# A change to a kernel

A Trainium2 kernel in Tile. Each change is traced through the code before it is run; then its result is given, and at the end why.

## The inputs

From the reference program:

~~~python
D_MODEL = 1024
BATCH = 1
SEQ = 256
DEPTH = 2
DEEPNORM_ALPHA = (2 * DEPTH) ** 0.25
DEEPNORM_BETA = (8 * DEPTH) ** -0.25
LN_EPS = 1e-5
RMS_EPS = 1e-6
NUM_BUCKETS = 32
REL_MAX_DIST = 2048
REL_HEADS = 4
GDN_HEADS = 6
GDN_DK = 128
GDN_DV = 128
GDN_CONV = 4
GDN_CHUNK = 64
GDN_QK = GDN_HEADS * GDN_DK
GDN_V = GDN_HEADS * GDN_DV
SWA_CONFIGS = ((128, 1), (512, 4), (2048, 16))
SWA_GROUPS = len(SWA_CONFIGS)
SWA_HEADS = 4
SWA_HEAD_DIM = 64
SWA_BLOCK = 128
SWA_QKV = SWA_GROUPS * SWA_HEADS * SWA_HEAD_DIM
SWA_OUT = SWA_HEADS * SWA_HEAD_DIM
DIFF_HEADS = 4
DIFF_HEAD_DIM = 64
DIFF_QK = DIFF_HEADS * 2 * DIFF_HEAD_DIM
DIFF_V = DIFF_HEADS * 2 * DIFF_HEAD_DIM
Q_BLOCK = 128
GLA_HEADS = 4
GLA_DK = 64
GLA_DV = 128
GLA_GATE_RANK = 16
GLA_GATE_TAU = 16.0
GLA_CHUNK = 64
GLA_QK = GLA_HEADS * GLA_DK
GLA_V = GLA_HEADS * GLA_DV
D_FF = 2816
FFN_CONV = 3
EVEN_SIZES = (GDN_QK, GDN_QK, GDN_V, GDN_V, GDN_HEADS, GDN_HEADS, SWA_QKV, SWA_QKV, SWA_QKV)
N_MIXERS = 2
def setup_inputs(seed=0):
    out = dict(first_inputs(seed))
    for name, value in second_inputs(seed + 1).items():
        if name != "x":
            out[name + "_2"] = value
    return out
def setup_inputs(seed=0):
    import zlib
    import numpy as np
    out = dict(_drawn_inputs(seed))
    spreads = {}
    factors = {'gdn_norm_w': 3.852,
     'diff_lambda': 3.701,
     'diff_norm_w': 2.851,
     'gla_b_gate': 3.303,
     'gla_norm_w': 3.129,
     'ffn_conv_b': 2.767,
     'ret_gn_g_2': 8.0,
     'router_b_2': 4.097}
    for name, (base, spread) in spreads.items():
        noise = np.random.default_rng([zlib.crc32(name.encode()), seed]).standard_normal(out[name].shape)
        drawn = base * np.exp(spread * noise) if base else spread * noise
        out[name] = jnp.asarray(drawn.astype(out[name].dtype))
    for name, factor in factors.items():
        out[name] = (out[name] * factor).astype(out[name].dtype)
    return out
~~~

## The kernel

This version passes the check below. Parts that the changes do not touch are left out, as marked.

~~~python
import math
from contextlib import ExitStack, contextmanager
import numpy as np
import concourse.bass as bass
import concourse.tile as tile
from concourse import mybir
F32 = mybir.dt.float32
F32R = mybir.dt.float32r
I32 = mybir.dt.int32
U8 = mybir.dt.uint8
AF = mybir.ActivationFunctionType
ALU = mybir.AluOpType
# ... lines 13 to 15 left out
P = 128
S = 256
NT = S // P
D = 1024
KD = D // P
# ... lines 21 to 27 left out
SWA_H = 4
GRP = 3
RET_H = 8
N_EXP = 16
# ... lines 32 to 34 left out
def _consts():
# ... lines 36 to 67 left out
    off, cols, pos = {}, [], 0
# ... lines 69 to 81 left out
    ln = 255 - np.arange(384)
# ... lines 83 to 90 left out
    def __init__(self, gen, slot, ready=None, done=None):
        self.gen, self.slot, self.ready, self.done = gen, slot, ready, done
class Net:
    AHEAD_L = 5
    AHEAD_S = 2
    def __init__(self, ctx, tc, T, log=None):
# ... lines 97 to 105 left out
        self.wp = e(tc.tile_pool(name="wp", bufs=6))
# ... lines 107 to 110 left out
        self.wq = self.lnlast = None
        self.n = 0
        self.flip = 0
# ... lines 114 to 120 left out
        nc.gpsimd.affine_select(
            self.ident, self.ident, pattern=[[-1, P]], compare_op=ALU.not_equal,
            fill=1.0, base=0, channel_multiplier=1,
# ... lines 124 to 150 left out
    def drive(self, filler=None, chains=(), per=1):
        pend, active = list(chains), []
        alive = filler is not None
        def fill(n):
# ... lines 155 to 205 left out
    def bank(self):
        return self.pmm.tile([P, 512], F32, tag="mm", name=self.nm("ps"))
# ... lines 208 to 234 left out
    def cols(self, pool, src, n, m, tag):
        nc = self.nc
        ps = self.bank()
# ... lines 238 to 246 left out
    def wload(self, src, shape, ring="w"):
        i = self.li
        self.li += 1
        if self.rec:
            self.loads.append((src.tensor.name, src.offset, [list(a) for a in src.ap], shape, ring))
        if self.rec:
            self._loads_to(i)
        elif self.wq is None:
            self._loads_to(i + self.AHEAD_L)
        return i
    def _loads_to(self, i):
        while self.lnext <= min(i, len(self.loads) - 1):
            name, off, ap, shape, ring = self.loads[self.lnext]
            if ring == "wq" and self.wq is None:
                break
            n = int(np.prod(shape[1:]))
            pool = self.wp if ring == "w" else self.wq
            t = pool.tile([P, 2048], F32, tag="w", name=self.nm("w"))
            v = t[:, :n]
            if len(shape) == 3:
                v = v.rearrange("p (a b) -> p a b", a=shape[1])
            self.nc.sync.dma_start(v, bass.AP(tensor=self.byname[name], offset=off, ap=ap))
            self.ltile[self.lnext] = v
            self.lnext += 1
    def wtile(self, i):
        return self.ltile[i]
# ... lines 273 to 279 left out
    def _splits_to(self, last, j):
        if not self.rec:
            last = min(last, next(e for e in self.ends if e > j) - 1)
# ... lines 283 to 305 left out
        mm = self.nc.tensor.matmul
        mm(ps, lh, rh, start=first, stop=False)
        mm(ps, lh, rl, start=False, stop=False)
        mm(ps, ll, rh, start=False, stop=last)
# ... lines 310 to 313 left out
    def build_xT(self, xn, cols=None, fill=None):
# ... lines 315 to 339 left out
    def affine(self, out, in_, cols, k, on_act):
        a, b = cols[0][:, k : k + 1], cols[1][:, k : k + 1]
        if on_act:
            self.nc.scalar.activation(out, in_, AF.Identity, scale=a, bias=b)
        else:
            self.nc.vector.tensor_scalar(out, in_, a, b, op0=ALU.mult, op1=ALU.add)
    def projT(self, piece, cut, x, post):
        xh, xl = x
        ps = self.bank()[:, :S]
        wh, wl = self.wsplit(piece, cut)
        ps = ps[: wh.shape[2]]
# ... lines 351 to 386 left out
    def outproj(self, wd, ys, acc, n):
        last = []
# ... lines 389 to 414 left out
    def outproj_ln(self, wd, ys, x, gate=None):
        with self.tc.tile_pool(name=self.nm("op"), bufs=1) as op, self.psum_phase(acc=4, x=1) as self.pc:
            if gate is not None:
                gate = self.ada_gate(op, gate)
            acc = self.newacc()
            self.drive(self.outproj(wd, ys, acc, len(ys)))
            self.ln(op.tile([P, NT, D], F32, name=self.nm("lnt")), x, acc, gate)
# ... lines 422 to 428 left out
        ps = self.bank()
# ... lines 430 to 433 left out
        tt = self.nc.vector.tensor_tensor
# ... lines 435 to 453 left out
    def ln(self, tmp, x, acc, gate=None):
        nc = self.nc
        mvs, rss = [], []
        for t in range(NT):
            r = tmp[:, t, :]
            st = self.sm.tile([P, 2, 6], F32, tag="lnst", name=self.nm("lnst"))
            mv = self.sm.tile([P, 2], F32, tag="lnmv", name=self.nm("lnmv"))
            rs = self.sm.tile([P, 2], F32, tag="lnrs", name=self.nm("lnrs"))
            for h in range(2):
                sl = slice(h * 512, h * 512 + 512)
                a = acc[t][h]
                if gate is not None:
                    nc.vector.tensor_tensor(r[:, sl], a, gate[:, sl], op=ALU.mult)
                    a = r[:, sl]
                nc.vector.scalar_tensor_tensor(r[:, sl], x[:, t, sl], ALPHA, a, op0=ALU.mult, op1=ALU.add)
                nc.vector.bn_stats(st[:, h, :], r[:, sl])
            nc.vector.bn_aggr(mv, st)
            nc.gpsimd.tensor_scalar(rs[:, 0:1], mv[:, 1:2], LN_EPS, None, op0=ALU.add)
            self.rsqrt(rs[:, 0:1], rs[:, 0:1], 1)
            nc.gpsimd.tensor_scalar(rs[:, 1:2], mv[:, 0:1], rs[:, 0:1], -1.0, op0=ALU.mult, op1=ALU.mult)
            mvs.append(mv)
            rss.append(rs)
        for t in range(NT):
            r, mv, rs = tmp[:, t, :], mvs[t], rss[t]
            a = nc.scalar.activation(x[:, t, :512], r[:, :512], AF.Identity, scale=rs[:, 0:1], bias=rs[:, 1:2])
            b = nc.vector.tensor_scalar(x[:, t, 512:], r[:, 512:], mv[:, 0:1], rs[:, 0:1],
                                        op0=ALU.subtract, op1=ALU.mult)
        self.lnlast = (a.ins, b.ins)
# ... lines 482 to 491 left out
    def silu2(self, out, y, tmp):
        self.nc.scalar.activation(tmp, y, AF.Tanh, scale=0.5)
        self.nc.vector.scalar_tensor_tensor(out, tmp, 1.0, y, op0=ALU.add, op1=ALU.mult)
    def ffn(self, layer, xn, x):
# ... lines 496 to 499 left out
        with self.tc.tile_pool(name=self.nm("ffn"), bufs=2) as fp, self.psum_phase(acc=4, x=1) as self.pc:
            acc = self.newacc()
# ... lines 502 to 504 left out
            cw = fp.tile([P, 4, n2], F32, name="ffcw", bufs=1)
# ... lines 506 to 523 left out
            def work():
                pend = []
                for f in range(NFF):
                    if f % 2 == 0:
                        ws = [self.wload(wup[:, :, s, f * P : f * P + 2 * P], [P, KD, 2 * P]) for s in range(2)]
                        wd = self.wload(wdn[:, f : f + 2, :], [P, 2, D])
# ... lines 530 to 538 left out
    def rel_tiles(self, pool):
# ... lines 540 to 542 left out
        oh, line = tmp[:32, :384], tmp[:SWA_H, 384:]
# ... lines 544 to 549 left out
        nc.gpsimd.affine_select(anti, anti, pattern=[[1, P]], compare_op=ALU.not_equal,
                                fill=1.0, base=-(P - 1), channel_multiplier=1)
        yield
        ps = self.bank()
# ... lines 554 to 557 left out
        base = dl[:, :]
# ... lines 559 to 585 left out
    def even_mixer(self, x, n_ada=0):
# ... lines 587 to 591 left out
        with tc.tile_pool(name="em", bufs=2) as gp, self.psum_phase(c0=2, c1=2, x=1) as self.pc:
# ... lines 593 to 633 left out
            def swa_qk(i, b0):
                tl = (qb, kb)[i]
                w = self.wload(win[:, :, o_qb + i * 768 + b0 * P : o_qb + i * 768 + b0 * P + 2 * P],
                               [P, KD, 2 * P])
# ... lines 638 to 641 left out
            def swa_v(g):
                w = self.wload(win[:, :, o_qb + 1536 + g * 256 : o_qb + 1536 + g * 256 + 256], [P, KD, 256])
# ... lines 644 to 648 left out
            def swa_unit(h, t, last):
# ... lines 650 to 659 left out
                for g in range(GRP):
                    blk, po = (g * SWA_H + h) // 2, (h % 2) * 64
# ... lines 662 to 665 left out
                    nc.tensor.matmul(ps[:, o : o + nk], qb[po : po + 64, blk, t * P : t * P + P],
                                     kb[po : po + 64, blk, :nk], start=True, stop=True)
# ... lines 668 to 670 left out
                    elif t == 1 and g == 1:
# ... lines 672 to 675 left out
                    elif t == 1 and g == 2:
# ... lines 677 to 683 left out
                po = self.cb("x")
                for j in range(nb):
                    g, kt = j // (t + 1), j % (t + 1)
                    nc.tensor.matmul(po[:, :64], pT[:, j, :], vb[:, kt, g, h * 64 : h * 64 + 64],
                                     start=j == 0, stop=j == nb - 1)
                nc.vector.tensor_scalar(on_b[:, t, h * 64 : h * 64 + 64], po[:, :64], r, None, op0=ALU.mult)
                yield
                if last:
# ... lines 692 to 723 left out
            for h in range(H):
                chains.append(Chain(lambda h=h: self.gdn_head(gp, h, s3, gs), f"c{h % 2}",
                                    lambda h=h: ("qkv", h) in fl, ("gdn", h)))
            for h in range(SWA_H):
                for t in range(NT):
                    chains.append(Chain(lambda h=h, t=t: swa_unit(h, t, h == SWA_H - 1 and t == 1), "x",
                                        lambda: "swa" in fl))
            for hp in range(0, H, 2):
                chains.append(Chain(lambda hp=hp: pair_end(hp), "f",
# ... lines 733 to 738 left out
    def gdn_scalars(self, mp, o_b, gs):
# ... lines 740 to 743 left out
        w = self.wload(gs["win"][:, :, o_b : o_b + 2 * H], [P, KD, 2 * H])
        z = mp.tile([P, NT, 2 * H], F32, name="gz", bufs=1)
        ab = mp.tile([P, 2 * H], F32, name="alb", bufs=1)
        for i, n in enumerate(("gdn_a_log", "gdn_dt_bias")):
            r = self.lp.tile([P, D], F32, tag="row", bufs=1, name=self.nm("alr"))
# ... lines 749 to 756 left out
        gs["cw"] = self.cols(mp, [(0, 4, T["gdn_conv_w"][0].rearrange("j (b c) -> b j c", c=P))], 18, 4, "gcw")
# ... lines 758 to 763 left out
        nc.scalar.activation(u, u, AF.Exp, scale=-1.0)
        nc.scalar.activation(u, u, AF.Ln, bias=1.0)
        nc.vector.scalar_tensor_tensor(u, z, 0.0, u, op0=ALU.max, op1=ALU.add)
        nc.scalar.activation(beta, u[:, :, :H], AF.Exp, scale=-1.0)
# ... lines 768 to 771 left out
        ps = self.bank()
# ... lines 773 to 789 left out
    def gdn_head(self, gp, h, s3, gs):
        nc = self.nc
        tt, stt, ts = nc.vector.tensor_tensor, nc.vector.scalar_tensor_tensor, nc.vector.tensor_scalar
        mm = nc.tensor.matmul
        c = gs["c"]
        self.flags.add(("go", h))
        bank = lambda: self.cb(f"c{h % 2}")
        if h % 2 == 0:
            gs["on", h] = (gp.tile([P, NT, 2 * P], F32, tag="gon", name=self.nm("gon")),
                           self.sm.tile([P, NT, 2], F32, tag="goss", name=self.nm("goss")))
        on, ss = gs["on", h - h % 2]
        pqk = bank()
        pv = bank()
# ... lines 803 to 817 left out
        for t in range(NT):
            ts(kq[:, 2 * t, :], pqk[:, (2 + t) * P : (3 + t) * P], rn[:, 2 + t : 3 + t], None, op0=ALU.mult)
            ts(kq[:, 2 * t + 1, :], pqk[:, t * P : t * P + P], rn[:, t : t + 1], float(P) ** -0.5,
# ... lines 821 to 824 left out
        pT = bank()
# ... lines 826 to 831 left out
        for t in range(NT):
            ts(vb[:, t, :], pv[:, t * P : t * P + P], gs["hb"][:, t, h : h + 1], None, op0=ALU.mult)
        yield
        pT2 = bank()
        for t in range(NT):
            mm(pT2[:, (1 + t) * P : (2 + t) * P], gs["g"][:, t, h : h + 1].to_broadcast([P, P]), c["U"],
# ... lines 838 to 845 left out
        nc.scalar.activation(dd[:, 0], dd[:, 0], AF.Exp, scale=-1.0)
# ... lines 847 to 849 left out
        pk = bank()
# ... lines 851 to 861 left out
        ps = bank()
# ... lines 863 to 867 left out
        nc.gpsimd.tensor_copy(dt.rearrange("p t a b -> p (t a) b"),
                              self.ident[:, None, :].to_broadcast([P, 2 * NT, P]))
        mask = lambda lv: mk[:, lv : lv + 1, :].to_broadcast([P, NT, 2 * P])
        nc.vector.copy_predicated(df, mask(0), na.rearrange("p t a b -> p t (a b)"))
        yield
        for lv in range(1, 7):
            ps = bank()
# ... lines 875 to 879 left out
            ps = bank()
# ... lines 881 to 890 left out
        pd = bank()
# ... lines 892 to 896 left out
        pe = bank()
# ... lines 898 to 900 left out
        pd = bank()
# ... lines 902 to 904 left out
        pe = bank()
        mm(pe[:, :P], dt[:, 1, 1, :], vb[:, 1, :], start=True, stop=True)
        self.copy(dl[:, 1, :], pe[:, :P])
        po = bank()
        mm(po[:, :P], qk[:, 0, :], dl[:, 0, :], start=True, stop=True)
        yield
        jk = gp.tile([P, P], F32, tag="gjk", name=self.nm("gjk"), bufs=1)
        mm(po[:, P : 2 * P], kqT[:, 4, :], st, start=True, stop=False)
        mm(po[:, P : 2 * P], qk[:, 1, :], dl[:, 1, :], start=False, stop=True)
        for t in range(NT):
            src = po[:, t * P : t * P + P]
# ... lines 916 to 918 left out
    def rms_gate(self, pool, on, ss, nw, n, gate, ys):
# ... lines 920 to 925 left out
        for t in range(NT):
# ... lines 927 to 930 left out
            if gate is not None:
                nc.gpsimd.tensor_tensor(on[:, t, :], on[:, t, :], gate[:, t, :], op=ALU.mult)
# ... lines 933 to 935 left out
    def odd_mixer(self, x, xn, n_ada=0):
# ... lines 937 to 939 left out
        tt, stt = nc.vector.tensor_tensor, nc.vector.scalar_tensor_tensor
        mm = nc.tensor.matmul
        act = nc.scalar.activation
        with tc.tile_pool(name="om", bufs=2) as op, self.psum_phase(d0=1, d1=1, g=3) as self.pc:
            one = lambda shape, nm, dt=F32: op.tile(shape, dt, name=nm, bufs=1)
# ... lines 945 to 948 left out
            self.ln_fix(oo.rearrange("p a t c -> p a (t c)"), xn, 0, 0, 1)
# ... lines 950 to 983 left out
            def gate_proj():
                w = self.wload(win[:, :, 3072:3088], [P, KD, 16])
# ... lines 986 to 989 left out
            def pT(off, dst, scale, flag, b0=0):
                for b in (b0,):
                    w = self.wload(win[:, :, off + b * P : off + b * P + 256], [P, KD, 256])
                    for j in range(2):
                        def post(ps, b=b, j=j):
# ... lines 995 to 997 left out
                            elif scale == 1.0:
                                self.copy(dst[:, b + j, :], ps)
                            else:
                                act(dst[:, b + j, :], ps, AF.Copy, scale=scale)
                            if b + j == dst.shape[1] - 1:
                                fl.add(flag)
                        yield from self.projT(w, lambda v, j=j: v[:, :, j * P : j * P + P], x, post)
            def pN(off, dst, flag, post1, b0):
                for b in (b0,):
                    w = self.wload(win[:, :, off + b * 256 : off + b * 256 + 256], [P, KD, 256])
# ... lines 1008 to 1016 left out
            def gla():
# ... lines 1018 to 1025 left out
                act(uf, uf, AF.Exp, scale=-1.0)
# ... lines 1027 to 1044 left out
                def decay(lv):
# ... lines 1046 to 1049 left out
                    tt(o, v, v[:, :, 0:1, s - 1 : s].to_broadcast([P, 4 * (64 >> lv), 2, s]), op=ALU.subtract)
                    act(dl, dl, AF.Abs)
                    act(dl, dl, AF.Exp, scale=-1.0)
# ... lines 1053 to 1059 left out
                for lv in range(6, -2, -1):
# ... lines 1061 to 1063 left out
                    elif lv == 0:
# ... lines 1065 to 1068 left out
                    for n in range(4):
                        for e in range(2):
                            po = e * 64
                            mm(pa[e][:, n * P : n * P + P], ke[po : po + 64, n, :], qe[po : po + 64, n, :],
                               start=True, stop=True)
                    for e in range(2):
                        nc.vector.copy_predicated(aT[:, e], m[:, None, :].to_broadcast([P, 4, P]),
# ... lines 1076 to 1081 left out
                for b in range(2):
                    act(ke[:, b, :], bv[:, b, 0, :], AF.Exp, scale=-1.0, bias=bv[:, b, 0, P - 1 : P])
# ... lines 1084 to 1094 left out
                for h in range(4):
                    po = (h % 2) * 64
                    mm(ps[po : po + 64, (h // 2) * P : (h // 2) * P + P], kn[:, h // 2, po : po + 64],
# ... lines 1098 to 1119 left out
            def diff_unit(h, t):
# ... lines 1121 to 1127 left out
                stt(sc, ps[:, : 2 * nk].rearrange("p (j k) -> p j k", j=2), 0.125,
                    self.rel[:, h : h + 1, 256 - nk :].to_broadcast([P, 2, nk]), op0=ALU.mult, op1=ALU.add)
# ... lines 1130 to 1153 left out
            def r_post(d, ps):
                self.silu2(d, ps, d)
# ... lines 1156 to 1169 left out
            for h in range(4):
                for t in range(NT):
                    chains.append(Chain(lambda h=h, t=t: diff_unit(h, t), f"d{t}",
                                        lambda: {"dfq", "dfk", "dfv"} <= fl, ("df", h, t)))
            chains.append(Chain(lambda: self.rms_gate(op, onc, ssc, dnw, 4, None, ysc), "f",
# ... lines 1175 to 1177 left out
    def ada_init(self):
        nc, T = self.nc, self.T
        cc = self.cols(self.const, [(0, 1, T["c_2"].rearrange("o (b j c) -> (o b) j c", c=P, j=1))],
                       KD, 1, "adacc").rearrange("p m n -> p (m n)")
        th = self.sm.tile([P, KD], F32, tag="adath", name="adath", bufs=1)
        self.silu2(th, cc, th)
        nc.vector.tensor_scalar(cc, th, 0.5, None, op0=ALU.mult)
        ab = T["ada_b_2"].rearrange("i j (b m c) -> (i j b) m c", c=P, m=1)
        self.adac = self.cols(self.const, [(0, 1, ab)], 96, 1, "adac").rearrange("p m (i b) -> p (m i) b", b=24)
# ... lines 1187 to 1190 left out
    def ada(self, n):
# ... lines 1192 to 1199 left out
        for _ in range(min(n, len(self.adaq))):
            i, c = self.adaq.pop(0)
            w = self.T["ada_w_2"][i // 2, i % 2].rearrange("(k p) c -> p k c", p=P)
            wi = self.wload(w[:, :, c * 256 : c * 256 + 256], [P, KD, 256])
            wt = self.wtile(wi)
            ps = self.bank()
            for k in range(KD):
                q = (k % 4) * 32
                nc.tensor.matmul(ps[q : q + 32, :256], self.adas[:, k : k + 1].to_broadcast([P, 32]),
                                 wt[:, k, :], start=k < 4, stop=k >= 4, tile_position=(0, q))
# ... lines 1210 to 1219 left out
    def ada_gate(self, pool, i):
        g = pool.tile([P, D], F32, tag="adag", bufs=1, name=self.nm("adag"))
        return self.ada_gate_to(g, i)
    def ada_gate_to(self, g, i):
        for a in range(2):
            ps = self.bank()
            for b in range(4):
                self.nc.tensor.matmul(ps[:, b * P : b * P + P],
                                      self.adac[:, i, 16 + 4 * a + b : 17 + 4 * a + b].to_broadcast([P, P]),
                                      self.ident, start=True, stop=True)
            self.copy(g[:, a * 512 : a * 512 + 512], ps)
        return g
    def sb_attention(self, x, xn):
# ... lines 1233 to 1235 left out
        mm, act = nc.tensor.matmul, nc.scalar.activation
        tt, stt = nc.vector.tensor_tensor, nc.vector.scalar_tensor_tensor
        ys = [None] * 8
        with tc.tile_pool(name="sb", bufs=2) as sp, self.psum_phase(z0=2, z1=2, o=1) as self.pc:
            one = lambda shape, nm: sp.tile(shape, F32, name=nm, bufs=1)
            c = self.cload(sp, "TriN", "negones")
            self.ln_fix(one([P, NT, D], "sbfix"), xn, 0, 1, 1)
            msk = one([P, 384], "sbm")
            nc.vector.memset(msk, 0.0)
            for o in (0, 256):
                nc.gpsimd.affine_select(msk[:, o : o + P], msk[:, o : o + P], pattern=[[1, P]],
                                        compare_op=ALU.is_gt, fill=-BIG, base=0, channel_multiplier=-1)
            self.lnset()
            qT, kT, v = one([P, 8, S], "sbq"), one([P, 8, S], "sbk"), one([P, NT, D], "sbv")
            def qk(i, b0):
                dst = (qT, kT)[i]
                w = self.wload(win[:, :, i * D + b0 * P : i * D + b0 * P + 256], [P, KD, 256])
                for b in (b0, b0 + 1):
                    def post(ps, b=b):
                        if i == 0:
                            act(dst[:, b, :], ps, AF.Copy, scale=0.125)
# ... lines 1257 to 1260 left out
            def vp(j):
                w = self.wload(win[:, :, 2 * D + j * 256 : 2 * D + j * 256 + 256], [P, KD, 256])
# ... lines 1263 to 1267 left out
            def pair(b):
# ... lines 1269 to 1275 left out
                for e in range(2):
# ... lines 1277 to 1280 left out
                    act(u, u, AF.Exp, scale=-1.0)
                    act(u, u, AF.Ln, bias=1.0)
                    stt(u, zm, 0.0, u, op0=ALU.max, op1=ALU.add)
                    sps.append(u)
                    zms.append(zm)
# ... lines 1286 to 1295 left out
                po = self.cb("o")
                for a in range(3):
                    for e in range(2):
                        h = 2 * b + e
                        kt, q = ((0, 0), (0, 1), (1, 1))[a]
                        mm(po[e * 64 : e * 64 + 64, q * P : q * P + P], v[:, kt, h * 64 : h * 64 + 64],
                           sps[e][:, (kt + q) * P : (kt + q + 1) * P], start=a < 2, stop=a != 1)
                y = ys[b] = self.newyT()
                self.hilo(y[0], y[1], po[:, :S])
# ... lines 1305 to 1312 left out
    def rot_tables(self, pool):
        nc, T = self.nc, self.T
        ts, stt, act = nc.vector.tensor_scalar, nc.vector.scalar_tensor_tensor, nc.scalar.activation
# ... lines 1316 to 1324 left out
        ts(ang, ang, fr, None, op0=ALU.mult)
        def reduce(out, a, mul, add, unit):
            ts(k, a, mul, add, op0=ALU.mult, op1=ALU.add)
            ts(k, k, M, None, op0=ALU.add)
            ts(k, k, -M, unit, op0=ALU.add, op1=ALU.mult)
# ... lines 1330 to 1334 left out
        for nmt, sh in (("rotc", 0.25), ("rots", 0.0)):
            o = new(nmt)
            reduce(o, ang, 1.0 / TP, sh, 1.0)
            if sh:
                ts(o, o, 0.5 * math.pi, None, op0=ALU.add)
            ts(o, o, 3.1415925, -3.1415925, op0=ALU.min, op1=ALU.max)
            res.append(o)
# ... lines 1342 to 1346 left out
    def retention(self, x, xn):
# ... lines 1348 to 1350 left out
        mm, tt, ts = nc.tensor.matmul, nc.vector.tensor_tensor, nc.vector.tensor_scalar
        ys = [None] * 16
        with tc.tile_pool(name="rt", bufs=2) as rp, self.psum_phase(r=2, o=3) as self.pc:
            self.drive(self.rot_tables(rp))
            cs, sn = self.rot
            self.ln_fix(rp.tile([P, NT, D], F32, name="rtfix", bufs=1), xn, 1, 0, 1)
            dec = [self.cload(rp, f"DEC{h}")[f"DEC{h}"] for h in range(RET_H)]
            st = {}
            def proj_qk(hp):
                for i in range(2):
                    w = self.wload(win[:, :, i * D + hp * P : i * D + hp * P + 256], [P, KD, 256])
# ... lines 1362 to 1376 left out
            def proj_vg(hp, i):
# ... lines 1378 to 1381 left out
                for b in range(2):
                    w = self.wload(win[:, :, (2 + 2 * i) * D + hp * 256 + b * 256 : (2 + 2 * i) * D + hp * 256 + b * 256 + 256],
                                   [P, KD, 256])
                    def post(t, ps, b=b):
# ... lines 1386 to 1388 left out
                        else:
                            self.silu2(d, ps, d)
# ... lines 1391 to 1394 left out
            def pair(hp):
# ... lines 1396 to 1404 left out
                for e in range(2):
# ... lines 1406 to 1408 left out
                    sc.append(s)
# ... lines 1410 to 1412 left out
                for e in range(2):
                    po = self.cb("o")
                    pos.append(po)
                    for kt, t in ((0, 0), (0, 1), (1, 1)):
                        mm(po[:, t * 256 : t * 256 + 256], sc[e][:, (kt + t) * P : (kt + t + 1) * P],
                           v[:, kt, e * 256 : e * 256 + 256], start=kt == 0, stop=kt == t)
                    for t in range(NT):
                        bs = self.sm.tile([P, 6], F32, tag="rbs", name=self.nm("rbs"))
                        nc.vector.bn_stats(bs, po[:, t * 256 : t * 256 + 256])
# ... lines 1422 to 1424 left out
                ts(rs, mv[:, :, 1], LN_EPS, None, op0=ALU.add)
# ... lines 1426 to 1430 left out
                for e in range(2):
                    for t in range(NT):
                        i = 2 * e + t
                        sl = slice(e * 256, e * 256 + 256)
                        ts(on[:, t, sl], pos[e][:, t * 256 : t * 256 + 256], mv[:, i, 0:1], rs[:, i : i + 1],
# ... lines 1436 to 1443 left out
            for hp in range(0, RET_H, 2):
                items.append((None if hp < 4 else (lambda hp=hp: ("rt", hp - 4) in fl), lambda hp=hp: proj_qk(hp)))
                items.append((None if hp < 4 else (lambda hp=hp: ("rt", hp - 4) in fl), lambda hp=hp: proj_vg(hp, 0)))
                items.append((None if hp < 4 else (lambda hp=hp: ("rt", hp - 4) in fl), lambda hp=hp: proj_vg(hp, 1)))
# ... lines 1448 to 1452 left out
    def router(self, mp, hT):
        nc, T = self.nc, self.T
        tt, stt, ts = nc.vector.tensor_tensor, nc.vector.scalar_tensor_tensor, nc.vector.tensor_scalar
        red = nc.vector.tensor_reduce
        mm = nc.tensor.matmul
        E = N_EXP
        new = lambda n, *s: mp.tile([P, NT, *s], F32, tag="r_" + n, name=self.nm("r" + n), bufs=1)
        rw, rb, cst = self.moe_c
        ps = self.bank()
        for k in range(KD):
            q = (k % 4) * 32
            mm(ps[q : q + 32, :S], rw[:, k, :], hT[:, k, :], start=k < 4, stop=k >= 4, tile_position=(0, q))
        lT = mp.tile([P, S], F32, tag="r_lT", name=self.nm("rlT"), bufs=1)
        nc.vector.tensor_copy(lT, ps[:, :S])
        ps = self.bank()
# ... lines 1468 to 1470 left out
        tt(lg, ps[:, : NT * E].rearrange("p (t e) -> p t e", t=NT), rb[:, None, :].to_broadcast([P, NT, E]), op=ALU.add)
        bc = lambda v, n: v.to_broadcast([P, NT, n])
        mx, pr, sm = new("mx", 1), new("pr", E), new("sm", 1)
        red(mx, lg, axis=AX.X, op=ALU.max)
        tt(pr, lg, bc(mx, E), op=ALU.subtract)
        nc.scalar.activation(pr, pr, AF.Exp)
        red(sm, pr, axis=AX.X, op=ALU.add)
        nc.vector.reciprocal(sm, sm)
        tt(pr, pr, bc(sm, E), op=ALU.mult)
# ... lines 1480 to 1488 left out
        tt(m2, m2, lx, op=ALU.max)
        tt(m1, m1, m2, op=ALU.add)
        def first_max(v, n, rk):
# ... lines 1492 to 1494 left out
            tt(oh, oh, rk[:, None, :].to_broadcast([P, NT, n]), op=ALU.mult)
            red(r, oh, axis=AX.X, op=ALU.max)
            tt(oh, oh, bc(r, n), op=ALU.is_equal)
            return m, oh
        _, og = first_max(m1, 4, cst["rk4"])
        ts(og, og, -1.0, BIG, op0=ALU.add, op1=ALU.mult)
        lm = lg.rearrange("p t (g c) -> p t g c", c=4)
        for t in range(NT):
            tt(lm[:, t], lm[:, t], og[:, t, :, None].to_broadcast([P, 4, 4]), op=ALU.add)
# ... lines 1504 to 1510 left out
        tt(w2, v2, m1v, op=ALU.subtract)
        nc.scalar.activation(ex, w2, AF.Exp)
        ts(w1, ex, 1.0, None, op0=ALU.add)
        nc.vector.reciprocal(w1, w1)
        tt(w2, ex, w1, op=ALU.mult)
        comb = new("comb", E)
        tt(comb, sel, bc(w1, E), op=ALU.mult)
        for t in range(NT):
            stt(comb[:, t, :], o2[:, t, :], w2[:, t, :], comb[:, t, :], op0=ALU.mult, op1=ALU.add)
        tt(sel, sel, o2, op=ALU.add)
        ps = self.bank()
# ... lines 1522 to 1526 left out
        slot = new("slot", E)
        stt(slot, ps[:, : 2 * E].rearrange("p (t e) -> p t e", t=NT), 1000.0, sel, op0=ALU.add, op1=ALU.mult)
        ts(slot, slot, -1000.0, None, op0=ALU.add)
# ... lines 1530 to 1533 left out
        for r in range(3):
            ts(ex8[:, r, :], cnt, 64.0 * (r + 1), None, op0=ALU.is_gt)
        tt(ex8[:, 0, :], ex8[:, 0, :], ex8[:, 1, :], op=ALU.add)
        tt(ex8[:, 0, :], ex8[:, 0, :], ex8[:, 2, :], op=ALU.add)
        nc.vector.tensor_copy(exi, ex8[:, 0, :])
        return slot, comb, exi
    def moe_consts(self, pool):
        T, nc = self.T, self.nc
        rw = pool.tile([P, KD, 32], F32, name="rw")
        nc.gpsimd.memset(rw, 0.0)
        nc.gpsimd.dma_start(rw[:, :, :N_EXP], T["router_w_2"].rearrange("(k p) e -> p k e", p=P))
        rb = pool.tile([P, N_EXP], F32, name="rbias")
        src = T["router_b_2"]
        nc.gpsimd.dma_start(rb, bass.AP(tensor=src.tensor, offset=src.offset, ap=[[0, P], [1, N_EXP]]))
        cst = self.cload(pool, "iota64", "rk16", "rk4", "sel16")
        cst.update(self.cload(pool, "Lst"))
        cst["ones"] = self.ones
        self.moe_c = rw, rb, cst
    def moe(self, layer, xn, out=None):
        nc, T, tc = self.nc, self.T, self.tc
        tt, stt, ts = nc.vector.tensor_tensor, nc.vector.scalar_tensor_tensor, nc.vector.tensor_scalar
        mm = nc.tensor.matmul
        ia = 2 * layer + 1
        scale, shift = self.adac[:, ia, 8:16], self.adac[:, ia, :8]
        cols = self.ln_cols(1, layer, 0, ia)
        cst = self.moe_c[2]
        wg = T["moe_w_gate_2"][layer].rearrange("e (k p) f -> e p k f", p=P)
        wu = T["moe_w_up_2"][layer].rearrange("e (k p) f -> e p k f", p=P)
        wd = T["moe_w_down_2"][layer].rearrange("e (k p) d -> e p k d", p=P)
        NP = N_EXP // 2
# ... lines 1564 to 1582 stand in the diff
                for b in range(0, KD, 4):
                    ps = self.bank()
                    for j in range(4):
                        nc.tensor.transpose(ps[:, j * P : j * P + P], xn[:, t, (b + j) * P : (b + j + 1) * P],
                                            self.ident)
                    for j in range(4):
                        self.affine(hT[:, b + j, t * P : t * P + P], ps[:, j * P : j * P + P], cols, b + j, j % 2)
            xh, xl = big("T1", [P, NT, D], F32R), big("T2", [P, NT, D], F32R)
            nc.scalar.activation(xh, xn, AF.Copy)
            nc.gpsimd.tensor_tensor(xl, xn, xh.bitcast(F32), op=ALU.subtract)
# ... lines 1593 to 1614 stand in the diff
                ps = self.bank()
                for pr in range(NP):
                    for t in range(NT):
                        mm(ps[:, 16 * pr : 16 * pr + 16], pf[:, t, pr * P : pr * P + P].bitcast(F32), comb[:, t, :],
                           start=t == 0, stop=t == 1)
                for e in range(2):
                    sl = slice(64 * e, 64 * e + 64)
                    ts(cwt[sl], ps[sl, e : 128 : 18], 0.5, None, op0=ALU.mult)
                for pr in range(0, NP, 2):
                    ps = self.bank()
                    for j in range(2):
                        for t in range(NT):
# ... lines 1627 to 1682 stand in the diff
                    pef = pe.rearrange("p t e s -> p t (e s)")
                    for a in range(2):
                        ps = self.bank()
                        for k in range(4):
                            for t in range(NT):
# ... lines 1688 to 1695 stand in the diff
                    for e in range(2):
                        sl = slice(64 * e, 64 * e + 64)
                        ts(cwo[sl, r : r + 1], ps[sl, 256 + 2 * pr + e : 257 + 2 * pr + e], 0.5, None, op0=ALU.mult)
                    ps = self.bank()
# ... lines 1700 to 1736 stand in the diff
        self.wq = None
class _Recorded(Exception):
    pass
def network(tc, T, log):
    with ExitStack() as ctx:
        net = Net(ctx, tc, T, log)
        nc = net.nc
        x = net.newx()
        nc.sync.dma_start(x, T["x"][0].rearrange("(t p) d -> p t d", p=P))
        with net.segment(8), tc.tile_pool(name="fst", bufs=1) as net.fst:
            net.ln_init()
            net.ada_init()
            ada2 = lambda: [net.ada(n) for n in N_ADA[2:4]]
            xT = net.build_xT(x)
            for layer in range(2):
                if layer == 0:
                    ys = net.even_mixer(xT, N_ADA[0])
                    net.outproj_ln(T["w_out_even"][0], ys, x)
                else:
                    ys = net.odd_mixer(xT, x, N_ADA[1])
                    net.outproj_ln(T["w_out_odd"][0], ys, x)
                xT = net.build_xT(x, net.ln_cols(0, layer, 0), ada2())
                net.ffn(layer, x, xT)
                if layer == 0:
                    xT = net.build_xT(x, net.ln_cols(0, layer, 1), ada2())
        mc = ctx.enter_context(tc.tile_pool(name="mc", bufs=1))
        net.moe_consts(mc)
        with net.segment(8):
            net.drive(net.ada(48))
            xT = net.build_xT(x, net.ln_cols(0, 1, 1, 0))
# ... lines 1767 to 1777 left out
def kernel(**inputs):
# ... lines 1779 to 1781 left out
    def build(log):
        nc = bacc.Bacc("TRN2", target_bir_lowering=False, num_devices=1)
        T = {
            n: nc.dram_tensor(f"in_{n}_dram", a.shape, mybir.dt.from_np(a.dtype), kind="ExternalInput").ap()
            for n, a in arrays.items()
        }
        T["out"] = nc.dram_tensor("out_0_dram", (1, S, D), F32, kind="ExternalOutput").ap()
# ... lines 1789 to 1798 left out
~~~

## The check

Each version is built for the chip and then run in the instruction-level simulator with its race detector on. The run must end, and the outputs must be finite and agree with the reference within bounds. A version can fail by a data race, a semaphore race, a deadlock, NaN or inf, wrong values, a read of memory that it has not written, or a refusal by the build. The simulator fills memory that was never written with NaN and refuses most reads of bytes that still belong to an earlier tile. Tile gives a tile its slot at its first write; tiles of one tag take their slots in the order in which the code first writes them, while other ready work may be reordered; a deadlock over slots is found when the kernel is built.

## Change 1, to the kernel above

~~~diff
--- before.py
+++ after.py
@@ -1564,19 +1564,21 @@
         with tc.tile_pool(name=self.nm("wq"), bufs=8) as self.wq, \
                 tc.tile_pool(name=self.nm("moe"), bufs=1) as mp, \
                 self.psum_phase(acc=4, x=1) as self.pc:
-            pieces = []
+            pieces, nload = {}, 0
+            order = [(0, 0)]
             for pr in range(NP):
-                ps_ = []
-                for m, step in ((wg, 4), (wu, 4), (wd, 2)):
-                    for a in range(2):
-                        for e in range(2):
-                            n = m.shape[3]
-                            j = len(ps_)
-                            ps_.append(self.wload(m[2 * pr + e][:, a * step : a * step + step, :],
-                                                  [P, step, n], ring="w" if j in (0, 1, 10, 11) else "wq"))
-                pieces.append(ps_)
-            first = pieces[0][0]
-            self._loads_to(first + 13)
+                order += [(pr, 1), *([(pr + 1, 0)] if pr < NP - 1 else []), (pr, 2)]
+            for pr, m in order:
+                step, w = (4, 4, 2)[m], (wg, wu, wd)[m]
+                for a in range(2):
+                    for e in range(2):
+                        i = self.wload(w[2 * pr + e][:, a * step : a * step + step, :], [P, step, w.shape[3]],
+                                       ring="w" if nload % 14 < 6 else "wq")
+                        pieces.setdefault((pr, m), []).append(i)
+                        nload += 1
+            end = pieces[NP - 1, 2][-1]
+            self._loads_to(pieces[0, 0][0] + 13)
+            follow = lambda pr, m: self._loads_to(min(pieces[pr, m][-1] + 14, end + 5))
             big = lambda tag, shape, dt=F32: mp.tile(shape, dt, tag=tag, name=self.nm(tag), bufs=1)
             hT = big("T0", [P, KD, S])
             for t in range(NT):
@@ -1593,22 +1595,21 @@
             slot, comb, exi = self.router(mp, hT)
             io = cst["iota64"]
             pg = big("T0", [P, NT, N_EXP, 64], F32R)
-            for t in range(NT):
-                for a in range(2):
-                    tt(pg[:, t, 8 * a : 8 * a + 8, :], io[:, None, :].to_broadcast([P, 8, 64]),
-                   slot[:, t, 8 * a : 8 * a + 8, None].to_broadcast([P, 8, 64]), op=ALU.is_equal)
+            for a, b in ((0, 4), (4, 8), (8, 16)):
+                for t in range(NT):
+                    tt(pg[:, t, a:b, :], io[:, None, :].to_broadcast([P, b - a, 64]),
+                       slot[:, t, a:b, None].to_broadcast([P, b - a, 64]), op=ALU.is_equal)
             pf = pg.rearrange("p t e s -> p t (e s)")
             xg = big("xg", [P, KD, 16 * 64])
-            def gather(a):
+            def gather(a, b):
                 for k in range(KD):
-                    ps = self.bank()
+                    ps = self.bank()[:, : b - a]
                     n = 0
                     for t in range(NT):
                         for v in (xh, xl):
-                            mm(ps, v[:, t, k * P : k * P + P], pf[:, t, a * 512 : a * 512 + 512],
-                               start=n == 0, stop=n == 3)
+                            mm(ps, v[:, t, k * P : k * P + P], pf[:, t, a:b], start=n == 0, stop=n == 3)
                             n += 1
-                    self.affine(xg[:, k, a * 512 : a * 512 + 512], ps, cols, k, k % 2)
+                    self.affine(xg[:, k, a:b], ps, cols, k, k % 2)
             cwt = big("cwt", [P, NP])
             pt = big("pt", [P, NP, S], F32R)
             def back():
@@ -1627,56 +1628,58 @@
                             nc.tensor.transpose(ps[:, j * S + t * P : j * S + t * P + P],
                                                 pf[:, t, (pr + j) * P : (pr + j + 1) * P].bitcast(F32), self.ident)
                     self.copy(pt[:, pr : pr + 2, :].rearrange("p a b -> p (a b)"), ps)
-            gather(0)
+            gather(0, 256)
             acc = self.newacc()
             vals = [nc.values_load(exi[:1, pr : pr + 1], min_val=0, max_val=3) for pr in range(NP)]
-            def up(pr, xs, h, fill=None):
-                wt = [self.wtile(i) for i in pieces[pr]]
-                pg_, pu = self.bank(), self.bank()
-                for m, ps in ((0, pg_), (1, pu)):
-                    for k in range(KD):
-                        for e in range(2):
-                            mm(ps[64 * e : 64 * e + 64, :], xs(k, e), wt[4 * m + 2 * (k // 4) + e][:, k % 4, :],
-                               start=k == 0, stop=k == KD - 1)
-                self.silu2(h, pg_, h)
-                tt(h, h, pu, op=ALU.mult)
+            def up(pr, m, xs):
+                wt = [self.wtile(i) for i in pieces[pr, m]]
+                ps = self.bank()
+                for k in range(KD):
+                    for e in range(2):
+                        mm(ps[64 * e : 64 * e + 64, :], xs(k, e), wt[2 * (k // 4) + e][:, k % 4, :],
+                           start=k == 0, stop=k == KD - 1)
+                return ps
             def flip(h, hT):
                 ps = self.bank()
                 for f in range(4):
                     nc.tensor.transpose(ps[:, f * P : f * P + P], h[:, f * P : f * P + P], self.ident)
                 self.copy(hT.rearrange("p a b -> p (a b)"), ps)
-            def down(pr, hT, ptp, cw, first, last):
-                wt = [self.wtile(i) for i in pieces[pr]]
+            def down(pr, hT, cw, y):
+                wt = [self.wtile(i) for i in pieces[pr, 2]]
                 pd = [self.bank(), self.cb("x")]
                 for f in range(4):
                     for hf in range(2):
                         for e in range(2):
                             mm(pd[hf][64 * e : 64 * e + 64, :], hT[:, f, 64 * e : 64 * e + 64],
-                               wt[8 + 2 * (f // 2) + e][:, f % 2, hf * 512 : hf * 512 + 512],
+                               wt[2 * (f // 2) + e][:, f % 2, hf * 512 : hf * 512 + 512],
                                start=f == 0, stop=f == 3)
-                y = big("T2", [P, 2, D], F32R)
                 for hf in range(2):
                     sl = slice(hf * 512, hf * 512 + 512)
                     nc.scalar.activation(y[:, 0, sl], pd[hf], AF.Copy, scale=cw)
                     stt(y[:, 1, sl], pd[hf], cw, y[:, 0, sl].bitcast(F32), op0=ALU.mult, op1=ALU.subtract)
+            def scatter(ptp, y, first=False, last=False):
                 for t in range(NT):
                     for hf in range(2):
                         for v in range(2):
                             mm(acc[t][hf], ptp[:, t * P : t * P + P], y[:, v, hf * 512 : hf * 512 + 512],
                                start=first and v == 0, stop=last and v == 1)
-            ho = big("ho", [P, 3, 4, P])
+            ho = big("ho", [P, 3, 512])
             po = big("po", [P, 3, S], F32R)
             cwo = big("cwo", [P, 3])
-            def extra_up(pr, r):
+            xo = {}
+            def extra_gate(pr, r=0):
                 with tc.If(vals[pr] > r):
                     so = slot[:, :, 2 * pr : 2 * pr + 2]
                     ts(so, so, -64.0, None, op0=ALU.add)
                     if pr == 0:
-                        xo, pe = xg[:, :, 512 : 512 + P], xg[:, 0, 640:896]
+                        xo[r] = xg[:, :, 512 + r * P : 640 + r * P]
+                    elif r < 2:
+                        if r == 0:
+                            xo["room"] = big("T0", [P, 2, KD, P])
+                        xo[r] = xo["room"][:, r]
                     else:
-                        room = big("T0", [P, NT * D])
-                        xo, pe = room[:, :D].rearrange("p (k c) -> p k c", k=KD), room[:, D : D + 256]
-                    pe = pe.rearrange("p (t e s) -> p t e s", t=NT, e=2)
+                        xo[r] = fin[:, 1, :].rearrange("p (k c) -> p k c", k=KD)
+                    pe = big("pe", [P, NT, 2, 64])
                     for t in range(NT):
                         tt(pe[:, t], io[:, None, :].to_broadcast([P, 2, 64]),
                            so[:, t, :, None].to_broadcast([P, 2, 64]), op=ALU.is_equal)
@@ -1688,8 +1691,8 @@
                                 mm(ps[:, k * P : k * P + P], xn[:, t, (4 * a + k) * P : (4 * a + k + 1) * P],
                                    pef[:, t, :], start=t == 0, stop=t == 1)
                         for k in range(4):
-                            ts(xo[:, 4 * a + k, :], ps[:, k * P : k * P + P], scale[:, 4 * a + k : 4 * a + k + 1],
-                               shift[:, 4 * a + k : 4 * a + k + 1], op0=ALU.mult, op1=ALU.add)
+                            self.affine(xo[r][:, 4 * a + k, :], ps[:, k * P : k * P + P],
+                                        cols if pr == 0 else (scale, shift), 4 * a + k, k % 2)
                     ps = self.bank()
                     for t in range(NT):
                         mm(ps[:, 256:272], pef[:, t, :], comb[:, t, :], start=t == 0, stop=t == 1)
@@ -1700,37 +1703,59 @@
                     for t in range(NT):
                         nc.tensor.transpose(ps[:, t * P : t * P + P], pef[:, t, :], self.ident)
                     self.copy(po[:, r, :], ps[:, :S])
-                    h = big("h", [P, 512])
-                    up(pr, lambda k, e: xo[:, k, 64 * e : 64 * e + 64], h)
-                    flip(h, ho[:, r])
+                    ps = up(pr, 0, lambda k, e: xo[r][:, k, 64 * e : 64 * e + 64])
+                    self.silu2(ho[:, r, :], ps, ho[:, r, :])
+                    if r < 2:
+                        extra_gate(pr, r + 1)
+            def extra_up(pr, r=0):
+                with tc.If(vals[pr] > r):
+                    ps = up(pr, 1, lambda k, e: xo[r][:, k, 64 * e : 64 * e + 64])
+                    tt(ho[:, r, :], ho[:, r, :], ps, op=ALU.mult)
+                    flip(ho[:, r, :], ho[:, r, :].rearrange("p (f c) -> p f c", f=4))
                     if r < 2:
                         extra_up(pr, r + 1)
-            def extra_down(pr, r):
+            def extra_down(pr, r=0):
                 with tc.If(vals[pr] > r):
-                    down(pr, ho[:, r], po[:, r, :], cwo[:, r : r + 1], False, False)
+                    y = big("T0", [P, 2, D], F32R)
+                    down(pr, ho[:, r, :].rearrange("p (f c) -> p f c", f=4), cwo[:, r : r + 1], y)
+                    scatter(po[:, r, :], y)
                     if r < 2:
                         extra_down(pr, r + 1)
+            def gate_up(pr):
+                ps = up(pr, 0, lambda k, e: xg[:, k, (2 * pr + e) * 64 : (2 * pr + e) * 64 + 64])
+                follow(pr, 0)
+                h = big("h", [P, 512])
+                self.silu2(h, ps, h)
+                extra_gate(pr)
+                return h
+            h = gate_up(0)
             for pr in range(NP):
-                base = pieces[pr][0]
-                self._loads_to(base + 13)
-                h, hT = big("h", [P, 512]), big("hT", [P, 4, P])
-                up(pr, lambda k, e: xg[:, k, (2 * pr + e) * 64 : (2 * pr + e) * 64 + 64], h)
-                flip(h, hT)
-                extra_up(pr, 0)
+                ps = up(pr, 1, lambda k, e: xg[:, k, (2 * pr + e) * 64 : (2 * pr + e) * 64 + 64])
+                follow(pr, 1)
+                tt(h, h, ps, op=ALU.mult)
+                if pr == 0:
+                    gather(256, 512)
+                extra_up(pr)
                 if pr == 0:
                     back()
-                    gather(1)
+                    gather(512, 1024)
                     self.ln_fix(big("T1", [P, NT, D]), xn, 1, layer, 0)
-                self._loads_to(min(base + 19, pieces[-1][-1]))
-                main = lambda: down(pr, hT, pt[:, pr, :], cwt[:, pr : pr + 1], pr == 0, pr == NP - 1)
+                    fin = big("T1", [P, NT, D])
+                    self.ada_gate_to(fin[:, 0, :], ia)
+                elif pr > 1:
+                    scatter(pt[:, pr - 1, :], y)
+                hT = big("hT", [P, 4, P])
+                flip(h, hT)
                 if pr < NP - 1:
-                    main()
-                extra_down(pr, 0)
-                if pr == NP - 1:
-                    main()
-            gate = big("T2", [P, D])
-            self.ada_gate_to(gate, ia)
-            self.ln(big("T0", [P, NT, D]), xn, acc, gate)
+                    h = gate_up(pr + 1)
+                y = big("T2", [P, 2, D], F32R)
+                down(pr, hT, cwt[:, pr : pr + 1], y)
+                follow(pr, 2)
+                if pr == 0:
+                    scatter(pt[:, pr, :], y, first=True)
+                extra_down(pr)
+            scatter(pt[:, NP - 1, :], y, last=True)
+            self.ln(big("T0", [P, NT, D]), xn, acc, fin[:, 0, :])
             if out is not None:
                 self.ln_fix(big("T1", [P, NT, D]), xn, 1, layer, 1)
                 nc.sync.dma_start(out, xn)
~~~

### Trace

1. The diff in order.
   - Hunk 1: `pieces` becomes a dict keyed (pair, matrix), with load order (0,0), (0,1), (1,0), (0,2), (1,1), (2,0), (1,2) and so on. Rings go by `nload % 14 < 6`, over 6 slots in `wp` and 8 in `wq`. `follow` is new.
   - Hunk 2: `pg` is built in expert ranges 4, 4, 8; `gather(a, b)` takes column ranges of `xg`.
   - Hunk 3: `up` handles one matrix; `down` takes `y`; `scatter` is split off; `ho` becomes [P, 3, 512]; `extra_gate` is new, with `xo` in `xg`, in a T0 `room`, or in `fin`; `pe` is a tile of its own.
   - Hunk 4: `cols` or `(scale, shift)` goes through `affine`.
   - Hunk 5: `extra_gate`, `extra_up` and `extra_down` are separate `tc.If` chains; `extra_down` takes `y` from T0. The pair loop is software-pipelined with `gate_up(pr + 1)`, and `fin` takes T1.

2. Does the load order agree with consumption? Four loads per key. Indices from base b: (0,0) is b..b+3, (0,1) b+4..b+7, (1,0) b+8..b+11, (0,2) b+12..b+15. The consumers are gate 0, up 0, gate 1, down 0, so the order matches. The last key is (7,2); 24 keys give 96 loads. In `down`, index `2 * (f // 2) + e` runs 0..3, and in `up`, `2 * (k // 4) + e` does too. The first prefetch, to b+13, fills 6 + 8 = 14 slots. The indexing closes.

3. Does the gather cover its readers? `gather(0, 256)` covers experts 0..3, so pairs 0 and 1. `gather(256, 512)` and `gather(512, 1024)` run in iteration 0, before `gate_up(1)`. Operand shapes are [P, 256], [P, 256] and [P, 512], each inside a 512-float bank. `xo[r]` for pair 0 uses columns 512..639, 640..767 and 768..895; `extra_up(0)` reads them before `gather(512, 1024)` writes them. That holds.

4. Is every main pair scattered once into `acc`? Pair 0 is scattered in iteration 0 with `first=True`. Iteration 1 scatters nothing, iteration 2 scatters pair 1, iteration 7 scatters pair 6, and the tail scatters pair 7 with `last=True`. `y` in T2 is read before the next `down` writes its successor. The start flag sits only on pair 0 with v == 0, ahead of `extra_down(0)`, so the `has_written` rules of the Trainium skill's PSUM page are met: one start per bank, the rest accumulate.

5. Are T1 and `h` ordered? `xh` in T1 is last read by `gather(512, 1024)`, then the `ln_fix` temporary takes T1, then `fin`, whose half 0 is read by the final `ln`. Half 1 serves as `xo[2]` for pr > 0 only. `flip(h, hT)` reads the old `h` before `gate_up(pr + 1)` takes a new one. All closed.

6. What about T0, which has `bufs=1`? Its tenants are `hT`, then `pg` (read through `pf`), then `room` or the extra `y`, and last the temporary of the final `ln`. `pf` is last read by `back()` and `gather(512, 1024)` in iteration 0, so T0 is free after that. The order for iteration 0 from there is:
   - `h = gate_up(1)` reaches `extra_gate(1)`, where `xo["room"] = big("T0", [P, 2, KD, P])` is first written by `affine(xo[r]...)`.
   - `down(0)`.
   - `extra_down(0)`: `y = big("T0", [P, 2, D], F32R)`, first written by `activation(y[:, 0, sl], ...)`.
   - Iteration 1: `extra_up(1)` runs `up(pr, 1, lambda k, e: xo[r][:, k, ...])` and reads `room`.

   So `room` takes the only T0 slot, and the extra `y` asks for it while a reader of `room` is still ahead.

7. Could the scheduler run `extra_up(1)` before `extra_down(0)` and free the slot? `extra_up(1)` does `tt(ho[:, r, :], ho[:, r, :], ps, ...)` and then flips into `ho[:, r, :]`. `extra_down(0)` reads `ho[:, r, :]` as the stationary operand in `down`. `ho` is one tile made once, so the write in `extra_up(1)` is behind the read in `extra_down(0)`. That gives a cycle: extra `y` needs the T0 slot, the slot needs `extra_up(1)` done with `room`, and `extra_up(1)` needs `extra_down(0)` done with `ho`, which contains the write of extra `y`. The `If` conditions are runtime values, so both bodies are laid out at build time whatever the counts are. The cycle is in the build and does not depend on data.

8. Do middle and last trips repeat it? In iteration 3, `extra_gate(4)` makes a new `room`, then `extra_down(3)` asks for T0, then iteration 4 reads `room`. The pattern is the same. In iteration 7 there is no `gate_up`, so only the earlier trips close the cycle.

9. Is `ho` also clobbered? `extra_gate(1)` writes `ho[:, r, :]`, `po[:, r, :]` and `cwo[:, r]` for pair 1 before `extra_down(0)` reads them for pair 0. If pairs 0 and 1 both overflow, pair 0's extra output is computed from pair 1's gate, mask and weight. Finite wrong values would follow, but only in a kernel that builds.

10. Does `follow` add pressure? `follow(0, 0)` goes to b+3+14 = b+17, so loads b+14..b+17 are asked for before `extra_gate(0)` reads b..b+3. Load b+14 has nload 14, ring `w`, and wants the slot of b+0. If loads written before an `If` cannot be placed after it, that is a second slot cycle; the scheduler's freedom there is not settled by the printed lines. Step 7 needs no such assumption.

11. Other operands: VectorE and ScalarE read `ps` from PSUM one tensor at a time, with the other input in SBUF; `pe` is made by `tt` before its matmuls; `ho[:, r, :]` is written by tanh in `silu2` before it is read. Those are legal. In bytes, `ho` keeps its size (3 × 512 × 4) and `pe` adds 512 bytes per partition, while `room` and the extra `y` are 8 KiB each, the size of `pg`.

12. Weighing: the T0 cycle of step 7 is certain on every schedule and is met when the kernel is built. The overwrite of step 9 needs a run and overflowing pairs, so it comes later. The forecast is a slot deadlock between `room` and the T0 `y` of `extra_down`.

Verdict before the run: it deadlocks (chance of passing: 7 in 100).

### Result

The version deadlocked.

~~~text
DeadlockException: Deadlock detected!
Tile w_2104_12296 (needed by I-12297, InstDMACopy from kernel.py::268) is waiting for a slot of tag 'w' of pool 'wp' (bufs=6); all of that tag's slots are held by w_2013_11608, w_2014_11610, w_2015_11612, w_2016_11614, w_2037_11813, w_2038_11815.
Tile T0_2106_12309 (needed by I-12308, BassTileConditionalBlock from kernel.py::1718) is waiting for a slot of tag 'T0' of pool 'moe_1944' (bufs=1); all of that tag's slots are held by T0_2080_12093.
Tile w_2102_12292 (needed by I-12293, InstDMACopy from kernel.py::268) is waiting for a slot of tag 'w' of pool 'wq_1943' (bufs=8); all of that tag's slots are held by w_1953_11269, w_1954_11271, w_2039_11817, w_2040_11819, w_2075_12080, w_2076_12082, w_2077_12084, w_2078_12086.
If the tiles on a line above must be live at the same time, raise bufs= for their tag or give some of them another tag.
  line 1821, in kernel: nc = build(log)
  line 1814, in build: with tile.TileContext(nc) as tc:
~~~

## Trying a fix

Step 7 found this cycle. T0_2080_12093 is the `room` of `extra_gate(1)`; T0_2106_12309, needed by the block from line 1718, is the `y` of `extra_down(0)`. The waiting tiles w_2102 and w_2104 need weights which that block still reads. Ordering `extra_gate(pr + 1)` after `extra_down(pr)` also mends step 9.

~~~diff
--- before.py
+++ after.py
@@ -1727,7 +1727,7 @@
                 h = big("h", [P, 512])
                 self.silu2(h, ps, h)
-                extra_gate(pr)
                 return h
             h = gate_up(0)
+            extra_gate(0)
             for pr in range(NP):
                 ps = up(pr, 1, lambda k, e: xg[:, k, (2 * pr + e) * 64 : (2 * pr + e) * 64 + 64])
@@ -1755,4 +1755,6 @@
                     scatter(pt[:, pr, :], y, first=True)
                 extra_down(pr)
+                if pr < NP - 1:
+                    extra_gate(pr + 1)
             scatter(pt[:, NP - 1, :], y, last=True)
             self.ln(big("T0", [P, NT, D]), xn, acc, fin[:, 0, :])
~~~

T0 now passes from the extra `y` of one pair to the `room` of the next, and `ho`, `po` and `cwo` are consumed before they are rewritten. Gate weights live longer, but the pending down and gate matrices are eight loads within a window of fourteen slots. The risk is a second fault in the new `tc.If` chains or `follow` that the deadlock hid; passing is likelier than not. Chance of passing: 77 in 100.

The patched version passed the check.

The run confirms that the build's T0 cycle is gone and that the check finds no other fault in the patched version; it was not run on a chip. The patch cures the fault. It gives up placing the next pair's extra gate before `down(pr)`; `gate_up(pr + 1)` stays early. That neighbouring pairs both overflow is not shown by the run. One phrase is false: the waiting tiles "need weights". They need slots, still held by weights that the block reads.

## Why change 1 failed

With `bufs=1`, if the next tile of a tag is first written, in code order, before the last reader of the tile that holds the slot, the build needs that reader to be able to finish first. It deadlocks when that reader must itself wait for the block that makes the first write. The rule comes from the slot order stated with the check and from the message. Before the change, each `room` was made and read inside one `extra_up` block, and `extra_down` followed with its `y` in T2, so no T0 tile lived across it.

On a chip. The build stops while the instructions are being ordered, so no program exists and nothing reaches a chip.

The trace in hindsight. Step 7 decided it, on the order set out in step 6, and the T0 line of the message bears it out. Step 11 is false: "`pe` adds 512 bytes per partition"; [P, NT, 2, 64] in F32 is 2 × 2 × 64 × 4 = 1024 bytes.

Step 10's doubt is settled for pair 0. The held names fit b+14 to b+17 already having `wp` slots, so `follow(0, 0)` ahead of `extra_gate(0)` did not stop the build. The patched version leaves every `follow` call where it was and builds.

By the printed lines, step 9's overwrite is gone from the patched version too, since `extra_gate(pr + 1)` now comes after `extra_down(pr)`. The failing version never ran, so its effect was not seen.

To carry over. When a loop is software-pipelined and a tile from the next trip's first stage now lives across the current trip's last stage, list every tile of its tag first written in between. With `bufs=1`, check whether the reader that frees the slot must itself follow the block asking for it, here through `ho`. Check as well whether buffers shared by both trips, here `ho`, `po` and `cwo`, are rewritten before the last stage reads them.
